# A change to a kernel

A Trainium2 kernel in Tile for eight cores. Each change is traced through the code before it is run; then its result is given, and at the end why.

## The inputs

From the reference program:

~~~python
D_MODEL = 1024
BATCH = 1
SEQ = 256
DEPTH = 2
GRID_W = 64
CTX_LEN = 256
RMS_EPS = 1e-6
N_MOD = 9
D_FF = 2816
POOL_WINDOWS = (2, 4, 8, 16)
POOL_GROUPS = len(POOL_WINDOWS)
POOL_DIM = D_MODEL // 2
POOL_GROUP_DIM = POOL_DIM // POOL_GROUPS
MLA_HEADS = D_MODEL // 128
QK_NOPE_DIM = 64
QK_ROPE_DIM = 32
QK_HEAD_DIM = QK_NOPE_DIM + QK_ROPE_DIM
V_HEAD_DIM = 64
Q_LORA_RANK = 768
KV_LORA_RANK = 256
ROPE_AXIS_DIM = QK_ROPE_DIM // 2
ROPE_THETA = 10000.0
ATTN_SCALE = 1.0 / math.sqrt(QK_HEAD_DIM)
QBLOCK = 128
AB_IN_DIM = POOL_DIM + Q_LORA_RANK + KV_LORA_RANK + QK_ROPE_DIM
AB_OUT_DIM = POOL_DIM + MLA_HEADS * V_HEAD_DIM
CONV_DIM = D_MODEL
CONV_WIDTH = 3
N_EVEN = (DEPTH + 1) // 2
N_ODD = DEPTH // 2
kernel_name = 'hybrid_pool_mla_shortconv_dit_block'
_drawn_inputs = setup_float32
def setup_float32(seed: int = 0) -> dict:
    key = jax.random.key(0)
    ks = jax.random.split(key, 24)
    def nrm(k, shape, scale):
        return jax.random.normal(k, shape, jnp.float32) * scale
    D, F = D_MODEL, D_FF
    return {
        'x': nrm(ks[0], (BATCH, SEQ, D), 1.0),
        'c': nrm(ks[1], (BATCH, D), 1.0),
        'ctx': nrm(ks[2], (BATCH, CTX_LEN, D), 1.0),
        'c_ctx': nrm(ks[3], (D,), 1.0),
        'norm_g': 1.0 + nrm(ks[4], (DEPTH, 3, D), 0.02),
        'w_mod': nrm(ks[5], (DEPTH, D, N_MOD * D), 0.5 * D ** -0.5),
        'b_mod': nrm(ks[6], (DEPTH, N_MOD * D), 0.02),
        'ffn_w_gate': nrm(ks[7], (DEPTH, 2, D, F), D ** -0.5),
        'ffn_w_up': nrm(ks[8], (DEPTH, 2, D, F), D ** -0.5),
        'ffn_w_down': nrm(ks[9], (DEPTH, 2, F, D), F ** -0.5),
        'ab_w_in': nrm(ks[10], (N_EVEN, D, AB_IN_DIM), D ** -0.5),
        'pool_w': nrm(ks[11], (N_EVEN, POOL_GROUPS, POOL_GROUP_DIM, POOL_GROUP_DIM), POOL_GROUP_DIM ** -0.5),
        'pool_scale': 1.0 + nrm(ks[12], (N_EVEN, POOL_DIM), 0.1),
        'q_norm_g': 1.0 + nrm(ks[13], (N_EVEN, Q_LORA_RANK), 0.02),
        'w_uq': nrm(ks[14], (N_EVEN, Q_LORA_RANK, MLA_HEADS * QK_HEAD_DIM), Q_LORA_RANK ** -0.5),
        'kv_norm_g': 1.0 + nrm(ks[15], (N_EVEN, KV_LORA_RANK), 0.02),
        'w_ukv': nrm(ks[16], (N_EVEN, KV_LORA_RANK, MLA_HEADS * (QK_NOPE_DIM + V_HEAD_DIM)), KV_LORA_RANK ** -0.5),
        'ab_w_out': nrm(ks[17], (N_EVEN, AB_OUT_DIM, D), AB_OUT_DIM ** -0.5),
        'conv_w_in': nrm(ks[18], (N_ODD, D, 3 * CONV_DIM), D ** -0.5),
        'conv_w': nrm(ks[19], (N_ODD, CONV_WIDTH, CONV_DIM), CONV_WIDTH ** -0.5),
        'conv_w_out': nrm(ks[20], (N_ODD, CONV_DIM, D), CONV_DIM ** -0.5),
        'final_norm_g': 1.0 + nrm(ks[21], (D,), 0.02),
    }
def setup_float32(seed=0):
    import zlib
    import numpy as np
    out = dict(_drawn_inputs(seed))
    spreads = {}
    factors = {'ctx': 4.654,
     'norm_g': 3.898,
     'q_norm_g': 8.0,
     'w_uq': 2.669,
     'kv_norm_g': 8.0,
     'final_norm_g': 2.765}
    for name, (base, spread) in spreads.items():
        noise = np.random.default_rng([zlib.crc32(name.encode()), seed]).standard_normal(out[name].shape)
        drawn = base * np.exp(spread * noise) if base else spread * noise
        out[name] = __import__('jax').numpy.asarray(drawn.astype(out[name].dtype))
    for name, factor in factors.items():
        out[name] = (out[name] * factor).astype(out[name].dtype)
    return out
def setup_inputs():
    return {k: jnp.asarray(v).astype(jnp.bfloat16) for k, v in setup_float32(0).items()}
~~~

## The kernel

This version passes the check below. Parts that the changes do not touch are left out, as marked.

~~~python
import math
import numpy as np
import ml_dtypes
from concourse import mybir
import concourse.bass as bass
BF = mybir.dt.bfloat16
FH = mybir.dt.float16
F32 = mybir.dt.float32
I32 = mybir.dt.int32
AF = mybir.ActivationFunctionType
ALU = mybir.AluOpType
AX = mybir.AxisListType
GROUPS = [list(range(8))]
ALL = ("core_a", "core_b", "hbm")
EPS = 1e-6
SCALE = 1.0 / math.sqrt(96.0)
FB = 2
W1, W2, WM = 16, 8, 12
T = 16
def input_shard_spec():
    return {
        "x": (None, ALL, None),
# ... lines 23 to 36 left out
def _perm():
    return np.array([32 * R + 16 * h + t for h in range(2) for R in range(8) for t in range(T)])
def _rope():
    tok = np.arange(256)
    f = np.power(np.float32(10000.0), -np.arange(0, 16, 2, dtype=np.float32) / np.float32(16))
    ar = (tok // 64)[:, None].astype(np.float32) * f
    ac = (tok % 64)[:, None].astype(np.float32) * f
    cos = np.concatenate([np.cos(ar), np.cos(ar), np.cos(ac), np.cos(ac)], 1)
    sin = np.concatenate([np.sin(ar), np.sin(ar), np.sin(ac), np.sin(ac)], 1)
    return cos.astype(np.float32), sin.astype(np.float32)
# ... lines 47 to 59 left out
def kernel(tc, ins, outs):
    E = mybir.EngineType
    with tc.manual_schedule(engines={E.PE, E.DVE, E.Activation, E.Pool, E.SP}):
        _body(tc, ins, outs)
def _body(tc, ins, outs):
    nc = tc.nc
    out = outs[0]
    P = 128
# ... lines 68 to 71 left out
    two = np.tile(np.eye(32), (2, 2))
    sel_d = nc.inline_tensor(np.concatenate([np.tile(np.eye(T), (8, 1)), np.concatenate([two, 0 * two], 0)], 1).astype(bf), name="c_sel")
# ... lines 74 to 78 left out
    with tc.sbuf_pool(name="sb", bufs=1) as sb, tc.psum_pool(name="ps", bufs=1) as pp:
        V, A, TE, G = nc.vector, nc.scalar, nc.tensor, nc.gpsimd
        def tile(shape, dt, name):
            return sb.tile(list(shape), dt, name=name)
        def rot(shape, dt, name, bufs=2):
            return sb.tile(list(shape), dt, name=name, tag=name, bufs=bufs)
        def ptile(shape, dt, tag):
            return pp.tile(list(shape), dt, name="ps_" + tag, tag=tag, bufs=2 if tag in "gu" else 1)
        def after(dma, ins_):
            tc.add_manual_dep(dma.ins, ins_.ins.name, mybir.DependencyInfo(mybir.DependencyClass.Sync, mybir.DependencyReason.DATA), reason="pace")
        shared = []
        def rtile(shape, dt, name):
            t = tile(shape, dt, name)
            shared.append(t)
            return t
        NMOD = (32, 64, 24, 24, 24, 24)
        r_mod = [rtile([P, 8, n], F32, f"r_mod{i}") for i, n in enumerate(NMOD)]
        NU, NR = 14, 14
# ... lines 97 to 122 left out
        def load_mod(w, l, k, c0, c1, step=1024):
            for c in range(c0, c1, step):
                nc.sync.dma_start(out=w[:, c:c + step], in_=ins["w_mod"][l, :, k * 3072 + c:k * 3072 + c + step])
# ... lines 126 to 136 left out
        def load_ffn(l, i, dd=512, pairs=""):
            wg = rot([P, 8, 352], BF, "wg", FB)
            wu = rot([P, 8, 352], BF, "wu", FB)
            wd = rot([P, 3, 1024], BF, "wd", FB)
            def gen():
                for w, src in ((wg, "ffn_w_gate"), (wu, "ffn_w_up")):
                    name = "gu"[w is wu]
                    cuts = [(q, 2) for q in range(0, 8, 2)] if name in pairs else [(q, 1) for q in range(8)]
                    if name == "u" and pairs == "U":
                        cuts = ((0, 2), (2, 2), (4, 1), (5, 1), (6, 1), (7, 1))
                    for q, kk in cuts:
                        yield nc.sync.dma_start(out=w[:, q:q + kk, :],
                                                in_=ins[src][l, i, q * P:(q + kk) * P, :].rearrange("(k p) f -> p k f", p=P))
                for c in range(0, 1024, dd):
                    for j in range(3):
                        m = P if j < 2 else 96
                        yield nc.sync.dma_start(out=wd[0:m, j, c:c + dd], in_=ins["ffn_w_down"][l, i, j * P:j * P + m, c:c + dd])
            return (wg, wu, wd), gen()
# ... lines 155 to 197 left out
        with tc.collective(replica_groups=GROUPS, shared_outs=[t[:] for t in shared], sems=nsem) as cc:
            sems = iter(cc.sems)
            def gather(dst, src, pattern, **sizes):
                s = next(sems)
                inc = cc.remote_dma_broadcast_einops(dst, src, remote_sem=s, repeat=pattern, sizes=sizes)
                cc.wait_inc(s, inc, acquire=[dst])
            def scatter(dst, src, pattern, **sizes):
                s = next(sems)
                inc = cc.remote_dma_broadcast_einops(dst, src, remote_sem=s, rearrange=pattern, sizes=sizes)
                cc.wait_inc(s, inc, acquire=[dst])
            iu, ip = iter(r_u), iter(r_p)
            FC = ((0, 128), (1, 128), (2, 96))
            t3 = lambda ap: ap.rearrange("p (r t) -> p r t", t=T)
            def bc8(ap, n=T):
                return ap.unsqueeze(2).to_broadcast([P, 8, n])
# ... lines 213 to 216 left out
            msend = [tile([P, n], F32, f"modsend{i}") for i, n in enumerate(NMOD)]
            def mod_mm(idx, w, at, cols, j0, j1, tag="u", defer=False):
                n = (j1 - j0) * cols
                pm = ptile([P, 2 * n], F32, tag)
                for j in range(j0, j1):
                    o = 2 * cols * (j - j0)
                    TE.matmul(pm[:, o:o + 2 * cols], w[:, j * P:(j + 1) * P], scv[:, 0:2 * cols], start=True, stop=True)
                f = lambda: V.tensor_reduce(out=msend[idx][:, at // 2:at // 2 + n], in_=pm[:].rearrange("p (n w) -> p n w", w=2), axis=AX.X, op=ALU.add)
                return f if defer else f()
            def mod_send(idx):
                gather(r_mod[idx][:], msend[idx][:], "R p f -> S p R f")
            def mod_sum(idx):
                md = tile([P, NMOD[idx]], F32, f"modsum{idx}")
                V.tensor_reduce(out=md[:], in_=r_mod[idx][:].rearrange("p r f -> p f r"), axis=AX.X, op=ALU.add)
                return md
            bT, last = {}, {}
            SH, GS, GT = {}, {}, {}
            def ss_coef(key, l, k, m):
                mb = tile([P, 16], F32, "mb" + "%d%d%s" % key)
                V.tensor_tensor(out=mb[:], in0=m, in1=bT[l][:, k * 24:k * 24 + 16], op=ALU.add)
                gs = tile([P, 8], F32, "gs" + "%d%d%s" % key)
                V.scalar_tensor_tensor(out=gs[:], in0=mb[:, 8:16], scalar=1.0, in1=ng(l, k), op0=ALU.add, op1=ALU.mult)
                GS[key], SH[key] = gs[:], mb[:, 0:8]
            def gate_coef(key, l, k, m, mul):
                g2 = tile([P, 8], F32, "gt" + "%d%d%s" % key)
                V.tensor_tensor(out=g2[:], in0=m, in1=bT[l][:, k * 24 + 16:k * 24 + 24], op=ALU.add)
                if mul != 1.0:
                    V.tensor_scalar(out=g2[:], in0=g2[:], scalar1=mul, scalar2=None, op0=ALU.mult)
                GT[key] = g2[:]
# ... lines 246 to 260 left out
            def square(h):
                sq = rot([P, 8, T], BF, "sq", 4)
                V.tensor_tensor(out=sq[:], in0=h[:], in1=h[:], op=ALU.mult)
                return sq
            def mean_sq(sq):
                pms = ptile([P, T], F32, "st")
                TE.matmul(pms[:], epsl[:, 0:P], epsl[:, P:P + T], start=True, stop=False)
                for c in range(8):
                    TE.matmul(pms[:], ones[:], sq[:, c, :], start=False, stop=(c == 7))
                return pms
            def mean_sq2(sq):
                pms = ptile([P, 2 * T], F32, "st")
                TE.matmul(pms[:], epsl[:, 0:P], epsl[:, P:P + 2 * T], start=True, stop=False)
                for c in range(8):
                    TE.matmul(pms[:], ones[:], sq[:, c, :, :].rearrange("p a t -> p (a t)"), start=False, stop=(c == 7))
                return pms[:, 0:T], pms[:, T:2 * T]
            def stats(h):
                return mean_sq(square(h))
            def rs_b(rs):
                return rs[:].unsqueeze(1).to_broadcast([P, 8, T])
            def scaled(h, key):
                hg = rot([P, 8, T], F32, "hn", 4)
                V.tensor_tensor(out=hg[:], in0=h[:], in1=bc8(GS[key]), op=ALU.mult)
                return hg
            def norm_tail(*jobs, mid=None):
                normed(*((hg[:], hg, pms) for hg, pms, key in jobs), mid=mid)
                us = rot([P, len(jobs), 8, T], FH, "us%d" % len(jobs), 4 if len(jobs) == 1 else 1)
                for i, (hg, pms, key) in enumerate(jobs):
                    V.tensor_tensor(out=us[:, i], in0=hg[:], in1=bc8(SH[key]), op=ALU.add)
                last["own"] = us
                out = [send_u(us[:, i]) for i in range(len(jobs))]
                return out if len(jobs) > 1 else out[0]
            def norm_own(hg, pms, key, out):
                normed((hg[:], hg, pms))
                V.tensor_tensor(out=out, in0=hg[:], in1=bc8(SH[key]), op=ALU.add)
# ... lines 296 to 310 left out
            def send_u(us):
                d = next(iu)
                gather(d[:].rearrange("p r c t -> p r (c t)"), us.rearrange("p c t -> p (c t)"), "R p f -> S p R f")
                return d
            def sum_up(d):
                y = ptile([P, 8, T], F32, "y")
                for c in range(8):
                    TE.matmul(y[:, c, :], d[c // 4][:, (c % 4) * P:(c % 4 + 1) * P], sel[:, 0:T], start=True, stop=True)
                return y
            def update(h, d, gkey, y=None):
                y = sum_up(d) if y is None else y
                tmp = rot([P, 8, T], F32, "tmp")
                i = V.tensor_tensor(out=tmp[:], in0=y[:], in1=bc8(GT[gkey]), op=ALU.mult)
                V.tensor_tensor(out=h[:], in0=h[:], in1=tmp[:], op=ALU.add)
                return i
            def down(pairs, n, tag="o"):
                po = ptile([P, 512], F32, "o%d" % n if tag == "o" else tag)
                for i, (a, b) in enumerate(pairs):
                    TE.matmul(po[:], a, b[:, n * 512:(n + 1) * 512], start=(i == 0), stop=(i == len(pairs) - 1))
                return po
            def push(po, n, d, eng):
                pt = rot([P, 512], FH, "part%d" % n)
                i = (A.copy if eng is A else V.tensor_copy)(out=pt[:], in_=po[:])
                scatter(d[n][:], pt[:], "R (S t) f -> S (R t) f", t=T)
                last["push"] = i
            class Half:
                def __init__(self, u, w, tag="y"):
                    self.tag = tag
                    self.u, (self.wg, self.wu, self.wd) = u, w
                    self.sg = rot([P, 3, P], F32, "sg")
                    self.hh = rot([P, 3, P], FH, "hh")
                def mm(self, ps, w, ch, m):
                    for k in range(8):
                        TE.matmul(t3(ps), w[:, k, ch * P:ch * P + m], self.u[:, :, k, :], start=(k == 0), stop=(k == 7))
                def g(self, a=0, b=3):
                    if a == 0:
                        self.pg = ptile([P, 3, P], F32, "g")
                    for ch, m in FC[a:b]:
                        self.mm(self.pg[0:m, ch, :], self.wg, ch, m)
                    if b == 3:
                        A.activation(out=self.sg[:, 0:2, :], in_=self.pg[:, 0:2, :], func=AF.Silu)
                        A.activation(out=self.sg[0:96, 2, :], in_=self.pg[0:96, 2, :], func=AF.Silu)
                def up(self):
                    self.up_mm(0)
                    self.up_mm(1)
                    self.up_hh()
                    self.up_mm(2)
                def up_mm(self, ch):
                    if ch == 0:
                        self.pu = ptile([P, 2, P], F32, "u")
                    if ch < 2:
                        self.mm(self.pu[:, ch, :], self.wu, ch, P)
                        return
                    pv = ptile([96, P], F32, self.tag)
                    self.mm(pv[:], self.wu, 2, 96)
                    V.scalar_tensor_tensor(out=self.hh[0:96, 2, :], in0=pv[:], scalar=1.0 / 16, in1=self.sg[0:96, 2, :],
                                           op0=ALU.mult, op1=ALU.mult)
                def up_hh(self):
                    V.scalar_tensor_tensor(out=self.hh[:, 0:2, :], in0=self.pu[:], scalar=1.0 / 16, in1=self.sg[:, 0:2, :],
                                           op0=ALU.mult, op1=ALU.mult)
                def down(self, d):
                    for n in range(2):
                        push(down([(self.hh[0:m, ch, :], self.wd[0:m, ch, :]) for ch, m in FC], n), n, d, A)
                def down_both(self, d):
                    po = [ptile([P, 512], F32, "o%d" % n) for n in range(2)]
                    for n, ch in ((0, 0), (0, 1), (1, 0), (0, 2), (1, 1), (1, 2)):
                        m = FC[ch][1]
                        TE.matmul(po[n][:], self.hh[0:m, ch, :], self.wd[0:m, ch, n * 512:(n + 1) * 512], start=(ch == 0), stop=(ch == 2))
                        if ch == 2:
                            push(po[n], n, d, A)
            def warm(n, tag="g", w=P):
                d = ptile([P, 512], F32, tag)
                for _ in range(n):
                    TE.matmul(d[:, 0:w], ones[:], warmer[:, 0:w], start=True, stop=True)
            identh = tile([P, P], FH, "identh")
            px = ptile([P, 8, 64], BF, "g")
# ... lines 387 to 402 left out
            def mod0(j0, j1):
                for j in range(j0, j1):
                    TE.matmul(pm[:].rearrange("p a b c -> p (a b c)")[:, 4 * j:4 * j + 4], wm0[0][:, j * P:(j + 1) * P], scv[:, 0:4], start=True, stop=True)
            mod0(0, 8)
            st4 = ptile([P, 64], F32, "st")
            TE.matmul(st4[:], epsl[:, 0:P], epsl[:, P:P + 64], start=True, stop=False)
            for c in range(8):
                TE.matmul(st4[:], ones[:], sq4[:, c, :], start=False, stop=(c == 7))
# ... lines 411 to 427 left out
            def sum0(s, si):
                V.tensor_reduce(out=m0[s][:], in_=r_mod[0][:].rearrange("p r (f a) -> p a f r", a=2)[:, si], axis=AX.X, op=ALU.add)
# ... lines 430 to 445 left out
            V.tensor_copy(out=identh[:], in_=ident[:])
            warm(10, w=512)
            H = {n: Half(u0[n], w_a0, "o1") for n, s in order}
            rp = {n: next(ip) for n, s in order}
# ... lines 450 to 454 left out
            H["hB"].up()
            mod_mm(1, wm0[0], 0, 2, 16, 24, "y")
            H["hB"].down(rp["hB"])
            mod_mm(1, wm0[1], 32, 2, 0, 24, "st")
            mod_send(1)
            H["gA"].g()
# ... lines 461 to 470 left out
            def coefs1(s, si):
                gate_coef((0, 0, s), 0, 0, m1v[:, 0:8, si], 8.0)
                ss_coef((0, 1, s), 0, 1, m1v[:, 8:24, si])
# ... lines 474 to 516 left out
            class KV:
                def __init__(self, i):
                    self.i, self.n = i, 2 * T
                    self.pz = ptile([P, 4, 2 * T], F32, "g")
                def z(self, u):
                    a, b = ((0, 64), (32, 96))[self.i]
                    rows = (slice(0, 64), slice(64, 128))[self.i]
                    for c in range(2):
                        for k in range(8):
                            TE.matmul(t3(self.pz[:, c, :]), w_kv[:, k, c * P:(c + 1) * P], u[:, :, k, :], start=(k == 0), stop=(k == 7))
                    for k in range(8):
                        TE.matmul(t3(self.pz[rows, 2, :]), wkr[:, k, a:b], u[:, :, k, :], start=(k == 0), stop=(k == 7))
                def zev(self):
                    n = self.n
                    self.sq = tile([P, 2, n], BF, f"kvsq{self.i}")
                    A.activation(out=self.sq[:], in_=self.pz[:, 0:2, :], func=AF.Square)
                    self.hz = tile([P, 2, n], F32, f"kvhz{self.i}")
                    self.last = A.copy(out=self.hz[:], in_=self.pz[:, 0:2, :])
                    if self.i == 0:
                        self.kt = tile([64, n], FH, "kvkt")
                        V.tensor_tensor(out=self.kt[:], in0=self.pz[0:64, 2, :], in1=ktab[:], op=ALU.mult)
                    else:
                        A.copy(out=snd[self.i][64:128, 2, :], in_=self.pz[64:128, 2, :])
                def ss(self, tag):
                    n = self.n
                    self.ps = ptile([P, n], F32, tag)
                    TE.matmul(self.ps[:], epsl[:, 0:P], epsl[:, P:P + n], start=True, stop=False)
                    for c in range(2):
                        TE.matmul(self.ps[:], ones4[:], self.sq[:, c, :], start=False, stop=(c == 1))
                    if self.i == 0:
                        TE.matmul(self.pz[64:128, 3, :], sel[0:64, 16:80], self.kt[:], start=True, stop=True)
                        A.copy(out=snd[0][64:128, 2, :], in_=self.pz[64:128, 3, :])
                def norm(self, fill=()):
# ... lines 550 to 564 left out
                def keys(self, tag):
                    r, n, o = r_kv[self.i], self.n, 256 * self.i
                    pk = ptile([P, 8, n], F32, tag)
                    for c in range(3):
                        TE.matmul(pk[:], wk3[:, c, :], r[:, :, c, :], start=(c == 0), stop=(c == 2))
                    A.copy(out=kx[:, o:o + 8 * n], in_=pk[:].rearrange("p r t -> p (r t)"))
                def gap(self):
                    n = self.n
                    self.zv = tile([P, 2, 8, n], FH, f"kvzv{self.i}")
                    G.tensor_copy(out=self.zv[:], in_=r_kv[self.i][:, :, 0:2, :].rearrange("p r c t -> p c r t"))
                def vals(self, tag, copy):
                    n, o = self.n, 256 * self.i
                    nb, z = 8 * n // P, self.zv[:].rearrange("p c r t -> p c (r t)")
                    pv = ptile([P, nb, 64], F32, tag)
                    for b in range(nb):
                        for c in range(2):
                            TE.matmul(pv[:, b, :], z[:, c, b * P:(b + 1) * P], wv[:, c, :], start=(c == 0), stop=(c == 1))
                    copy(out=vt[:, o // P:o // P + nb, :], in_=pv[:])
            zp = tile([P, 2, P], FH, "zp")
            zw = tile([P, 2, 64], FH, "zw")
            def zq(h):
                pz = ptile([96, P], F32, "o%d" % h)
                for k in range(8):
                    TE.matmul(t3(pz[:]), w_q[:, k, :], uh[h][:, :, k, :], start=(k == 0), stop=(k == 7))
                zs = rot([96, P], FH, "zqs")
                A.copy(out=zs[:], in_=pz[:])
                gather(r_zq[h][:], zs[:], "R p f -> S p R f")
                sq = rot([96, P], BF, "sqq")
                A.activation(out=sq[:], in_=pz[:], func=AF.Square)
                return sq
            sss = tile([P, 2], F32, "sss")
            def ssq(*sq):
                ps = ptile([P, 2], F32, "st")
                for h in range(2):
                    TE.matmul(ps[:, h:h + 1], sq[h][:], ones4[0:96, 0:1], start=True, stop=True)
                return ps
            def ssq_send(ps):
                i = V.tensor_copy(out=sss[:], in_=ps[:])
                gather(r_ss[:], sss[:], "R p f -> S p R f")
                return i
            def pool_z(h):
                pz = ptile([P, P], F32, "u")
                for k in range(8):
                    TE.matmul(t3(pz[:]), w_pl[:, k, :], uh[h][:, :, k, :], start=(k == 0), stop=(k == 7))
                A.copy(out=zp[:, h, :], in_=pz[:])
            def pool_w():
                pw = ptile([P, 2, 64], F32, "y")
                for h in range(2):
                    TE.matmul(pw[:, h, :], zp[:, h, :], wpool[:], start=True, stop=True)
                A.copy(out=zw[:], in_=pw[:])
            wm1 = [None] * 3
            wci = tile([P, 8, 3, P], BF, "wci")
            wco = tile([P, 1024], BF, "wco")
            def load_l1(k, n=384):
                wm1[k] = rot([P, 3072], BF, "wm", 3)
                for c in range(0, 3072, n):
                    yield nc.sync.dma_start(out=wm1[k][:, c:c + n], in_=ins["w_mod"][1, :, k * 3072 + c:k * 3072 + c + n])
            def load_more():
                for c in range(1152, 3072, 384):
                    yield nc.sync.dma_start(out=wm0[2][:, c:c + 384], in_=ins["w_mod"][0, :, 2 * 3072 + c:2 * 3072 + c + 384])
                yield nc.sync.dma_start(out=wpool[:], in_=ins["pool_w"][0, 0])
                yield nc.sync.dma_start(out=band[:], in_=band_d[bass.ds(pid, 1), :, :, :].rearrange("o p h f -> (o p) h f"))
                yield nc.sync.dma_start(out=wo[0:64, :], in_=ins["ab_w_out"][0, bass.ds(pid * 64 + 512, 64), :])
                yield nc.sync.dma_start(out=wo[64:128, :], in_=ins["ab_w_out"][0, bass.ds(pid * 64, 64), :])
            def load_conv():
                n = 2
                for j in (1, 2, 0):
                    for k in range(0, 8, n):
                        yield nc.sync.dma_start(out=wci[:, k:k + n, j, :], in_=ins["conv_w_in"][0, k * P:(k + n) * P, bass.ds(pid * 128 + j * 1024, 128)]
                                                .rearrange("(k p) f -> p k f", p=P))
            def load_wco():
                for c in (0, 512):
                    yield nc.sync.dma_start(out=wco[:, c:c + 512], in_=ins["conv_w_out"][0, :, c:c + 512])
            def run(gen, n=99, gate=None):
                for i in range(n):
                    dma = next(gen, None)
                    if dma is None:
                        return
                    if gate is not None and i == 0:
                        after(dma, gate)
            sqA = zq(0)
            sqB = zq(1)
            ug = tile([P, 2, 8, T], FH, "ug")
            norm_own(hg, st, (0, 1, "g"), ug[:, 0])
            gate_coef((0, 1, "h"), 0, 1, m1v[:, 24:32, 0], 1.0)
            pool_z(0)
            for k in range(2):
                A.activation(out=wk3[:, k, 0:64], in_=wukv[:, k, 0:64], func=AF.Copy, scale=kvg[:, k:k + 1])
                A.activation(out=wv[:, k, :], in_=wukv[:, k, 64:128], func=AF.Copy, scale=kvg[:, k:k + 1])
            yg = sum_up(rp["gB"])
            ps_ss = ssq(sqA, sqB)
            update(hT["gB"], rp["gB"], (0, 0, "g"), yg)
            run(load_more(), gate=ssq_send(ps_ss))
            w_b0, g_b0 = load_ffn(0, 1, pairs="u")
            run(g_b0)
            run(load_l1(0))
            sq, hg = square(hT["gB"]), scaled(hT["gB"], (0, 1, "g"))
            ycat = tile([P, 256], FH, "ycat")
            qx = tile([P, 256], FH, "qx")
            def q_of(h):
                pq = ptile([P, P], F32, "u")
                for c in range(8):
                    TE.matmul(pq[:], wq[:, c, :], r_zq[h][:, c, :], start=(c == 0), stop=(c == 7))
                return lambda: V.tensor_tensor(out=qx[:, h * P:(h + 1) * P], in0=pq[:], in1=qtab[:, h * P:(h + 1) * P], op=ALU.mult)
            KH = KV(0)
            KH.z(uo)
            KH.zev()
            stB = mean_sq(sq)
            q0 = q_of(0)
            KH.ss("y")
            q1 = q_of(1)
            norm_own(hg, stB, (0, 1, "g"), ug[:, 1])
            warm(5, "o0")
            KG = KV(1)
            KG.z(ug)
            KG.zev()
            KH.norm()
            def rs_q():
                x, y, r, q, z, m = (tile([P, 2], F32, "rq_" + n) for n in "xyrqzm")
                return [z[:, 0:1], z[:, 1:2], m[:, 0:1], m[:, 1:2]], (
                    lambda: V.tensor_reduce(out=x[:], in_=r_ss[:].rearrange("p r h -> p h r"), axis=AX.X, op=ALU.add),
                    lambda: V.tensor_scalar(out=x[:], in0=x[:], scalar1=1.0 / 3.0 / SCALE / SCALE, scalar2=EPS / SCALE / SCALE, op0=ALU.mult, op1=ALU.add),
                    lambda: V.tensor_scalar(out=y[:].bitcast(I32), in0=x[:].bitcast(I32), scalar1=-0.5, scalar2=1594953728.0, op0=ALU.mult, op1=ALU.add),
                    lambda: V.tensor_tensor(out=r[:], in0=x[:], in1=y[:], op=ALU.mult),
                    lambda: V.tensor_tensor(out=r[:], in0=r[:], in1=y[:], op=ALU.mult),
                    lambda: V.scalar_tensor_tensor(out=q[:], in0=r[:], scalar=-2.2533052, in1=r[:], op0=ALU.add, op1=ALU.mult),
                    lambda: V.scalar_tensor_tensor(out=z[:], in0=q[:], scalar=2.2825189, in1=y[:], op0=ALU.add, op1=ALU.mult),
                    lambda: V.tensor_scalar(out=m[:], in0=z[:], scalar1=-1.0, scalar2=None, op0=ALU.mult))
            s_ps, pr, ri, prT, mx = {}, {}, {}, {}, {}
            def scores(h, i):
                if i == 0:
                    s_ps[h] = ptile([P, 512], F32, "g")
                TE.matmul(s_ps[h][:, i * 256:(i + 1) * 256], qx[:, h * P:(h + 1) * P], kx[:, i * 256:(i + 1) * 256], start=True, stop=True)
            def smax(h, i):
                mx[h, i] = tile([P, 1], F32, f"mx{h}{i}")
                V.reduce_max(out=mx[h, i][:], in_=s_ps[h][:, i * 256:(i + 1) * 256], axis=AX.X)
            def soft(h):
                nmx = tile([P, 1], F32, f"nmx{h}")
                V.scalar_tensor_tensor(out=nmx[:], in0=mx[h, 0][:], scalar=mx[h, 1][:], in1=rsq[2 + h], op0=ALU.max, op1=ALU.mult)
                pr[h] = tile([P, 512], FH, f"pr{h}")
                sm = tile([P, 1], F32, f"sm{h}")
                A.activation(out=pr[h][:], in_=s_ps[h][:], func=AF.Exp, bias=nmx[:], scale=rsq[h], accum_out=sm[:])
                ri[h] = (sm, tile([P, 1], F32, f"ri{h}"))
            def prob(h):
                pT = ptile([P, 4, P], FH, "u")
                for j in range(4):
                    TE.transpose(pT[:, j, :], pr[h][:, j * P:(j + 1) * P], identh[:])
                return pT
            rb = {}
            def recip(h):
                V.reciprocal(out=ri[h][1][:], in_=ri[h][0][:])
            dgs = [tile([P, P], FH, f"dg{h}") for h in range(2)]
            def diag(h):
                V.tensor_scalar(out=dgs[h][:], in0=identh[:], scalar1=ri[h][1][:], scalar2=1.0 / (1.0 / 1024.0), op0=ALU.mult, op1=ALU.mult)
            def bcast(h):
                pb = ptile([64, P], F32, "g")
                TE.matmul(pb[:], ones[:, 0:64], dgs[h][:], start=True, stop=True)
                rb[h] = rot([P, 8, T], F32, "tmp")[0:64].rearrange("p c t -> p (c t)")
                A.copy(out=rb[h], in_=pb[:])
            def prob_ev(h, pT, copy):
                prT[h] = tile([P, 4, P], FH, f"prT{h}")
                copy(out=prT[h][:], in_=pT[:])
            def pv(h):
                o_ps = ptile([64, P], F32, ("y", "st")[h])
                for j in range(4):
                    TE.matmul(o_ps[:], vt[:, j, :], prT[h][:, j, :], start=(j == 0), stop=(j == 3))
                return lambda: V.tensor_tensor(out=ycat[0:64, h * P:(h + 1) * P], in0=o_ps[:], in1=rb[h], op=ALU.mult)
            def proj(h, eng):
                for n in range(2):
                    push(down([(ycat[:, h * P:(h + 1) * P], wo[:])], n, "og"[h]), n, d[h], eng[n])
            warm(3, "o0")
            KG.ss("st")
            pool_z(1)
            rsq, steps = rs_q()
            q0()
            KG.norm(steps)
            for f in steps[-2:]:
                f()
            q1()
            KH.keys("o1")
            warm(8, "o0")
            pool_w()
            mod_mm(2, wm0[2], 0, 1, 0, 24, "st")
            mod_send(2)
            scores(0, 0)
            scores(1, 0)
            smax(0, 0)
            smax(1, 0)
            KH.gap()
            py = ptile([64, 256], F32, "o0")
            for h in range(2):
                TE.matmul(py[:], zw[:, h, :], band[:, h, :], start=(h == 0), stop=(h == 1))
            V.tensor_scalar(out=ycat[64:128, :], in0=py[:], scalar1=tabB[0:64, 85:86], scalar2=None, op0=ALU.mult)
            KG.keys("y")
            scores(0, 1)
            KG.gap()
            smax(0, 1)
            scores(1, 1)
            KH.vals("o1", A.copy)
            soft(0)
            warm(16, "o0")
            smax(1, 1)
            soft(1)
            KG.vals("y", V.tensor_copy)
            warm(4, "o0")
            pT0 = prob(0)
            recip(0)
            prob_ev(0, pT0, V.tensor_copy)
            diag(0)
            pT1 = prob(1)
            bcast(0)
            y0 = pv(0)
            recip(1)
            prob_ev(1, pT1, V.tensor_copy)
            diag(1)
            y0()
            bcast(1)
            y1 = pv(1)
            y1()
            d = [next(ip), next(ip)]
            proj(0, (A, V))
            proj(1, (A, V))
            md2 = mod_sum(2)
            ss_coef((0, 2, "h"), 0, 2, md2[:, 0:16])
            gate_coef((0, 2, "h"), 0, 2, md2[:, 16:24], 8.0)
            warm(14, "o0")
            A.activation(out=junk[:, 1:2], in_=junk[:, 0:1], func=AF.Silu)
            HN = ("hA", "hB")
            class Late:
                def __init__(self, d, gkey, key, n="hB"):
                    self.d, self.gkey, self.key, self.n = d, gkey, key, n
                def a(self):
                    update(hT[self.n], self.d, self.gkey)
                    self.sq, self.hg = square(hT[self.n]), scaled(hT[self.n], self.key)
                def b(self):
                    self.st = mean_sq(self.sq)
                def c(self, mid=None):
                    return norm_tail((self.hg, self.st, self.key), mid=mid)
            i = update(hT["hA"], d[0], (0, 1, "h"))
            w_a1, g_a1 = load_ffn(1, 0, dd=256)
            run(g_a1, 4, gate=i)
            run(load_l1(1))
            run(g_a1)
            w_b1, g_b1 = load_ffn(1, 1)
            red = [mod_mm(3, wm1[0], 0, 1, 0, 24, defer=True)]
            warm(6, "o0")
            sq, hg = square(hT["hA"]), scaled(hT["hA"], (0, 2, "h"))
            for f in red:
                f()
            stA = mean_sq(sq)
            us = [norm_tail((hg, stA, (0, 2, "h")))]
            late = Late(d[1], (0, 1, "h"), (0, 2, "h"))
            late.a()
            warm(24)
            mod_send(3)
            def late_mod(k):
                def f():
                    mod_mm(3 + k, wm1[k], 0, 1, 0, 24)
                    mod_send(3 + k)
                    warm(6)
                return f
            def late_coefs(k):
                def f():
                    md = mod_sum(3 + k)
                    ss_coef((1, k, "h"), 1, k, md[:, 0:16])
                    gate_coef((1, k, "h"), 1, k, md[:, 16:24], 64.0 if k == 1 else 8.0)
                return f
            def ffn_stage(us, w, gkey, key, late, mid=None, end=None, first=True, L=Late):
                X = Half(us[0], w)
                d = [next(ip), next(ip)]
                if hasattr(late, "sq"):
                    late.b()
                    us.append(late.c())
                    warm(8 if first else 5)
                    X.g()
                    X.up()
                else:
                    X.g(0, 2)
                    late.a()
                    X.g(2, 3)
                    X.up_mm(0)
                    late.b()
                    X.up_mm(1)
                    us.append(late.c(X.up_hh))
                    X.up_mm(2)
                X.down_both(d[0])
                if mid:
                    mid()
                Y = Half(us[1], w)
                Y.g()
                LA = L(d[0], gkey, key, "hA")
                if first:
                    LA.a()
                Y.up_mm(0)
                Y.up_mm(1)
                Y.up_hh()
                if first:
                    LA.b()
                    a = LA.c(lambda: Y.up_mm(2))
                else:
                    Y.up_mm(2)
                    LA.a()
                Y.down_both(d[1])
                if not first:
                    LA.b()
                    a = LA.c()
                if end:
                    end()
                else:
                    warm(W1)
                return [a], L(d[1], gkey, key)
            us, late = ffn_stage(us, w_b0, (0, 2, "h"), (1, 0, "h"), late, late_coefs(0), late_mod(1))
            g_conv = load_conv()
            run(g_conv, 9, gate=last["push"])
            def mid1():
                run(load_l1(2), gate=last["push"])
                run(g_conv, 2)
                late_coefs(1)()
            us, late = ffn_stage(us, w_a1, (1, 0, "h"), (1, 1, "h"), late, mid1, late_mod(2))
            zc = tile([P, 258], FH, "zc")
            V.memset(zc[:], 0.0)
            identf = tile([P, P], F32, "identf")
            V.tensor_copy(out=identf[:], in_=ident[:])
            selw = tile([P, 240], BF, "selw")
            V.memset(selw[:], 0.0)
            V.tensor_copy(out=selw[:, 112:128], in_=sel[:, 0:T])
            selm = tile([P, 8, T], F32, "selm")
            V.tensor_scalar(out=selm[:], in0=sel[:, 0:T].unsqueeze(1).to_broadcast([P, 8, T]), scalar1=1.0 / 1024.0, scalar2=None, op0=ALU.mult)
            nat = lambda ap, h: ap.rearrange("p (r h t) -> p h r t", h=2, t=T)[:, h]
            taps = tile([P, 3, P], FH, "taps")
            for w in range(3):
                G.tensor_scalar(out=taps[:, w, :], in0=identh[:], scalar1=tabB[:, 82 + w:83 + w], scalar2=None, op0=ALU.mult)
            bg = tile([P, 2, P], F32, "bg")
            for h in range(2):
                pc = [ptile([P, P], F32, t) for t in ("g", "u", "g")]
                for j in (1, 2, 0):
                    for k in range(8):
                        TE.matmul(t3(pc[j][:]), wci[:, k, j, :], us[h][:, :, k, :], start=(k == 0), stop=(k == 7))
                    if j == 1:
                        cg = tile([P, P], F32, f"cg{h}")
                        i = A.copy(out=cg[:], in_=pc[1][:])
                    if (h, j) == (0, 1):
                        run(g_conv, gate=i)
                        late.a()
                    if (h, j) == (0, 2):
                        late.b()
                        us.append(late.c())
                        late_coefs(2)()
                if h == 0:
                    run(g_b1, 5, gate=i)
                i = V.tensor_tensor(out=nat(zc[:, 1:257], h), in0=t3(pc[2][:]), in1=t3(cg[:]), op=ALU.mult)
                A.copy(out=bg[:, h, :], in_=pc[0][:])
                warm((16, 0)[h], "o0")
                if h == 0:
                    run(load_wco(), gate=i)
                    run(g_b1, 6)
            yb = tile([P, 2, P], FH, "yb")
            d = [next(ip), next(ip)]
            yc = []
            for h in range(2):
                yc.append(ptile([P, P], F32, ("st", "y")[h]))
                for w in range(3):
                    TE.matmul(t3(yc[h][:]), taps[:, w, :], nat(zc[:, w:w + 256], h), start=(w == 0), stop=(w == 2))
                V.scalar_tensor_tensor(out=yb[:, h, :], in0=yc[h][:], scalar=1.0 / 64, in1=bg[:, h, :], op0=ALU.mult, op1=ALU.mult)
            for h in range(2):
                for n in range(2):
                    push(down([(yb[:, h, :], wco[:])], n, "og"[h]), n, d[h], (A, V)[n])
                if h == 0:
                    run(g_b1, gate=last["push"])
            warm(16, "o0")
            rT = tile([P, 4, P], F32, "rT")
            rh = {n: rT[:, i, :] for i, n in enumerate(("hB", "hA", "g", "f"))}
            wide = {}
            for n, ap in (("g", GT[(1, 2, "h")]), ("f", fg)):
                wide[n] = tile([P, 8, T], F32, "wide_" + n)
                G.tensor_copy(out=wide[n][:], in_=bc8(ap))
            def rows(tag, i, *aps):
                ps = ptile([P, len(aps), P], F32, tag)
                for j, ap in enumerate(aps):
                    TE.transpose(ps[:, j, :], ap.rearrange("p c t -> p (c t)"), identf[:])
                A.copy(out=rT[:, i:i + len(aps), :], in_=ps[:])
            update(hT["hA"], d[0], (1, 1, "h"))
            sq = square(hT["hA"])
            hg = scaled(hT["hA"], (1, 2, "h"))
            warm(11, "o0")
            st = mean_sq(sq)
            warm(4)
            us = [norm_tail((hg, st, (1, 2, "h")))]
            rows("u", 1, hT["hA"][:], wide["g"][:], wide["f"][:])
            late = Late(d[1], (1, 1, "h"), (1, 2, "h"))
            late.a()
            warm(10)
            rows("u", 0, hT["hB"][:])
            class Fin:
                def __init__(self, d, gkey, key, n="hB"):
                    self.d, self.n, self.h = d, n, HN.index(n)
                def a(self):
                    y = ptile([P, P], F32, "g")
                    for c in range(8):
                        TE.matmul(y[:], selw[:, 112 - T * c:240 - T * c], self.d[c // 4][:, (c % 4) * P:(c % 4 + 1) * P], start=(c == 0), stop=(c == 7))
                    t, self.hg = (tile([P, P], F32, f"{n}{self.h}") for n in ("ft", "fg"))
                    self.ss = tile([P, 1], F32, f"fss{self.h}")
                    V.tensor_tensor(out=t[:], in0=y[:], in1=rh["g"], op=ALU.mult)
                    V.tensor_tensor(out=t[:], in0=t[:], in1=rh[self.n], op=ALU.add)
                    V.scalar_tensor_tensor(out=self.hg[:], in0=t[:], scalar=1.0, in1=t[:], op0=ALU.mult, op1=ALU.mult, accum_out=self.ss[:])
                    V.tensor_tensor(out=self.hg[:], in0=t[:], in1=rh["f"], op=ALU.mult)
                def b(self):
                    self.st = ptile([P, 1], F32, "st")
                    TE.matmul(self.st[:], epsl[:, 0:P], epsl[:, P:P + 1], start=True, stop=False)
                    TE.matmul(self.st[:], selm[:].rearrange("p c t -> p (c t)"), self.ss[:], start=False, stop=True)
                def c(self, mid=None):
                    y, r, q = (tile([P, 1], F32, f"{n}{self.h}") for n in ("fy", "fr", "fq"))
                    V.tensor_scalar(out=y[:].bitcast(I32), in0=self.st[:].bitcast(I32), scalar1=-0.5, scalar2=1594953728.0, op0=ALU.mult, op1=ALU.add)
                    V.tensor_scalar(out=r[:], in0=self.st[:], scalar1=y[:], scalar2=y[:], op0=ALU.mult, op1=ALU.mult)
                    V.tensor_scalar(out=self.hg[:], in0=self.hg[:], scalar1=y[:], scalar2=None, op0=ALU.mult)
                    V.scalar_tensor_tensor(out=q[:], in0=r[:], scalar=-2.2533052, in1=r[:], op0=ALU.add, op1=ALU.mult)
                    fs = tile([P, P], BF, f"fs{self.h}")
                    V.scalar_tensor_tensor(out=fs[:], in0=q[:].to_broadcast([P, P]), scalar=2.2825189, in1=self.hg[:], op0=ALU.add, op1=ALU.mult)
                    gather(r_fin[self.h][:].rearrange("p (c f) -> p c f", c=8), fs[:], "R (c t) f -> S (R t) c f", c=8)
                    nc.sync.dma_start(out=out[0].rearrange("(r h t) d -> h r t d", h=2, t=T)[self.h], in_=r_fin[self.h][:])
            us, late = ffn_stage(us, w_b1, (1, 2, "h"), None, late, first=False, L=Fin)
            late.a()
            warm(12)
            late.b()
            warm(12)
            late.c()
~~~

## The check

Each version is built for the chip and then run in the instruction-level simulator with its race detector on. The run must end, and the outputs must be finite and agree with the reference within bounds. A version can fail by a data race, a semaphore race, a deadlock, NaN or inf, wrong values, a read of memory that it has not written, or a refusal by the build. The simulator fills memory that was never written with NaN and refuses most reads of bytes that still belong to an earlier tile. Tile gives a tile its slot at its first write; tiles of one tag take their slots in the order in which the code first writes them, while other ready work may be reordered; a deadlock over slots is found when the kernel is built.

## Change 1, to the kernel above

~~~diff
--- before.py
+++ after.py
@@ -806,15 +806,13 @@
             run(load_l1(1))
             run(g_a1)
             w_b1, g_b1 = load_ffn(1, 1)
-            red = [mod_mm(3, wm1[0], 0, 1, 0, 24, defer=True)]
-            warm(6, "o0")
             sq, hg = square(hT["hA"]), scaled(hT["hA"], (0, 2, "h"))
-            for f in red:
-                f()
+            mod_mm(3, wm1[0], 0, 1, 0, 15)
             stA = mean_sq(sq)
             us = [norm_tail((hg, stA, (0, 2, "h")))]
             late = Late(d[1], (0, 1, "h"), (0, 2, "h"))
             late.a()
+            mod_mm(3, wm1[0], 0, 1, 15, 24)
             warm(24)
             mod_send(3)
             def late_mod(k):
@@ -835,7 +833,7 @@
                 if hasattr(late, "sq"):
                     late.b()
                     us.append(late.c())
-                    warm(8 if first else 5)
+                    warm(4 if first else 5)
                     X.g()
                     X.up()
                 else:
~~~

### Trace

1. Hunk 1 drops the deferred `red = [mod_mm(3, wm1[0], 0, 1, 0, 24, defer=True)]`, its `warm(6, "o0")` and the `for f in red` loop. In their place come `mod_mm(3, wm1[0], 0, 1, 0, 15)` before `mean_sq(sq)` and `mod_mm(3, wm1[0], 0, 1, 15, 24)` after `late.a()`. It touches PSUM tag "u" (two slots), `wm1[0]`, `msend[3]` and the order on PE and DVE. Hunk 2 changes `warm(8 if first else 5)` to `warm(4 if first else 5)`, on tag "g".

2. Parameters. `def mod_mm(idx, w, at, cols, j0, j1, tag="u", defer=False)` gives, for the first call, idx 3, at 0, cols 1, j0 0, j1 15. Then n = 15 and `pm` is [128, 30] F32, 120 bytes per partition, inside one bank. For j = 0, 7, 14 the offset o is 0, 14, 28, each with width 2, so all 30 columns are written. The weight slices run from 0 to 1920 of 3072.

3. The second call has n = 9 and `pm` [128, 18]. For j = 15, 19, 23 the offset `2 * cols * (j - j0)` is 0, 8, 16, and all 18 columns are written. Weight slices run 1920 to 3072, inside the 3072 columns that `load_l1(0)` fills in eight pieces of 384. Each matmul has start and stop set and nothing accumulates, so clearing the bank's written bits does no harm; the Trainium skill's PSUM page says the data stay.

4. Can the extra "u" tile jam the two slots? Each is released by its own reduce, issued by DVE straight after its matmuls because `defer` is False. The first reduce waits only on PE and on weights whose load is not gated by it. `late.a()` uses "y" through `sum_up`, `mean_sq` uses "st". No cycle is found among the printed lines.

5. Where do the results land? The reduce is `V.tensor_reduce(out=msend[idx][:, at // 2:at // 2 + n], ...)`. The destination depends on `at` and n, not on j0. First call: columns 0:15. Second call: `at` is again 0, so columns 0:9.

6. Is `at` supposed to carry the starting column? The earlier pair settles it: `mod_mm(1, wm0[0], 0, 2, 16, 24, "y")` has n = 16 and writes 0:16, then `mod_mm(1, wm0[1], 32, 2, 0, 24, "st")` has n = 48 and writes 16:64, which fills NMOD[1] = 64. So an offset of 30 would address column 15; the new call passes 0.

7. Result for `msend[3]`, shape [128, 24] since NMOD[3] = 24. Columns 0:9 hold chunks 15 to 23, written over chunks 0 to 8. Columns 9:15 hold chunks 9 to 14. Columns 15:24 are written by neither call. Before the change one call with n = 24 wrote 0:24.

8. Could another line fill columns 15:24? `msend = [tile([P, n], F32, f"modsend{i}") ...]` makes a separately named tile with no memset. The other printed calls with idx 3 + k are in `late_mod(k)`, called with k = 1 and 2, hence idx 4 and 5. Nothing printed writes these bytes.

9. Who reads them? `mod_send(3)` runs `gather(r_mod[idx][:], msend[idx][:], ...)` over all 24 columns, 9 of them unwritten on every core. That is a read of never-written memory, whatever the schedule. Further on, `mod_sum(3)` reduces the gathered values; `ss_coef((1, 0, "h"), ...)` takes `md[:, 0:16]`, including column 15, and the gate takes 16:24, wholly unwritten. The NaN fill would follow from there, and columns 0:9 would be wrong too.

10. The two writes to columns 0:9 are both on DVE and touch one tile, so Tile orders them; this overlap is no race. The gather follows both.

11. Hunk 2: `warm` writes a throwaway "g" tile that no one reads, and fewer matmuls remove no wait on data. The removed `warm(6, "o0")` is likewise a throwaway. Both close. `normed` is not printed and does not bear on the finding.

12. Weighing: the certain fault is the gather's read of `msend[3]` columns 15:24. NaN in the layer-1 coefficients and wrong values in columns 0:9 come after it, from the same missing offset. The forecast is a failure by reading memory never written, with NaN as its consequence.

Verdict before the run: it reads memory that it has not written, or goes out of bounds (chance of passing: 2 in 100).

### Result

The version read memory that it had not written, or went out of bounds.

~~~text
concourse.bass_interp.WorkerFailure: Worker process crashed during simulation: 2 (exit code 1), 3 (exit code 1), 4 (exit code 1), 5 (exit code 1), 6 (exit code 1), 7 (exit code 1), 8 (exit code 1)
Worker 2 raised RuntimeError: Attempt to read data for sbuf tensor modsend3_245 (id: 93) accessed memory that's partially uninitialized
(The other workers' errors are in this exception's `raised`, and on stderr.)
~~~

## Trying a fix

Steps 5 to 9 found this fault: `modsend3` in the message is `msend[3]`, whose columns 15:24 `mod_send(3)` gathers unwritten. The second `mod_mm(3, ...)` must pass `at` = 30, so that `at // 2` is 15. The other printed `mod_mm` calls have correct offsets.

~~~diff
--- before.py
+++ after.py
@@ -813,5 +813,5 @@
             late = Late(d[1], (0, 1, "h"), (0, 2, "h"))
             late.a()
-            mod_mm(3, wm1[0], 0, 1, 15, 24)
+            mod_mm(3, wm1[0], 30, 1, 15, 24)
             warm(24)
             mod_send(3)
~~~

The two reduces now write columns 0:15 and 15:24 of `msend[3]`, all 24 that `mod_send(3)` reads, each once and in chunk order. `at` is used only for that destination, so the PSUM and weight slices stay as they were. The remaining risk is a second fault from the new order on PE and DVE or from the two "u" tiles, which the crash could have hidden; each tile has its own prompt reduce, so this weighs little. Chance of passing: 94 in 100.

The patched version passed the check.

The passing run confirms that the two reduces together fill what the gather reads, and that the new order and the two "u" tiles bring no fault that the check finds; the patched version was not run on a chip. The patch cures the fault. It adds no order and gives up no part of the change. No other printed `mod_mm` call needs mending. The smaller `warm` counts were not tested alone.

## Why change 1 failed

The rule that decides the case is the check's own: memory that was never written may not be read by a send such as this gather, whatever the order of the instructions. Before the change one call with n = 24 wrote the whole of `msend[3]`, so `at` = 0 was right for it.

That the refused read is the gather's is likely: the gather is the only printed reader of that tile.

A chip would be harmed (not run): it would send whatever bytes stood in 15:24, and the shift, scale and gate coefficients of layer 1 with k = 0, which `late_coefs(0)` makes, would be wrong.

The trace in hindsight. The forecast was right. Step 5 decided it, by reading the slice off `at` and n; step 6 confirmed the meaning of `at` from the call with 32, which lands at column 16; steps 7 and 8 found columns 15:24 without a writer. Recounted, the widths 30 and 18 and the offsets 0, 14, 28 and 0, 8, 16 hold. Step 4's "No cycle is found among the printed lines" is settled by the patched version, which keeps the same two "u" tiles and was built. The wrong values in columns 0:9 of step 9 have the same cure, since the second reduce now starts at column 15. Step 11 set `normed` aside as not printed, and nothing rested on it.

To carry over. When one call that fills a send buffer is split by its input range, check that the output offset moves with the range, and add up the written columns against the width that the send reads.
